# A change to a kernel

A Trainium2 kernel in Tile for eight cores. Each change is traced through the code before it is run; then its result is given, and at the end why.

## The inputs

From the reference program:

~~~python
D_MODEL = 1024
BATCH = 1
SEQ = 512
DEPTH = 2
N_MEM = 256
EPS = 1e-6
HEAD_DIM = 128
RET_HEADS = D_MODEL // (2 * HEAD_DIM)
RET_DK = HEAD_DIM
RET_DV = HEAD_DIM
RET_CHUNK = 128
ROPE_BASE = 10000.0
HG_HEADS = D_MODEL // (2 * HEAD_DIM)
HG_DK = HEAD_DIM
HG_DV = HEAD_DIM
HG_CHUNK = 64
F_FLOOR = 1e-6
DSA_HEADS = D_MODEL // HEAD_DIM
DSA_HD = HEAD_DIM
DSA_BRANCHES = ((128, 1), (512, 4), (2048, 16))
DSA_BLOCK = 128
REL_BUCKETS = 32
REL_MAX_DIST = 2048
XA_HEADS = 4
XA_HD = D_MODEL // XA_HEADS
D_FF = ((8 * D_MODEL // 3 + 127) // 128) * 128
CONV_W = 3
N_EVEN = (DEPTH + 1) // 2
N_ODD = DEPTH // 2
EV_SIZES = (RET_HEADS * RET_DK, RET_HEADS * RET_DK, RET_HEADS * RET_DV, RET_HEADS * RET_DV,
            HG_HEADS * HG_DK, HG_HEADS * HG_DK, HG_HEADS * HG_DV, HG_HEADS * HG_DV)
EV_IN = sum(EV_SIZES)
EV_OUT = RET_HEADS * RET_DV + HG_HEADS * HG_DV
OD_IN = 3 * DSA_HEADS * DSA_HD
OD_OUT = DSA_HEADS * DSA_HD
~~~

The reference program's inputs, by name, type and shape, before any split over the cores:

~~~text
x: bfloat16 [1, 512, 1024]
mem: bfloat16 [1, 256, 1024]
mix_norm_g: bfloat16 [2, 1024]
ev_w_in: bfloat16 [1, 1024, 4096]
ev_ret_norm_g: bfloat16 [1, 4, 128]
ev_hg_norm_g: bfloat16 [1, 4, 128]
hg_lb_logits: bfloat16 [3, 512]
ev_w_out: bfloat16 [1, 1024, 1024]
od_w_in: bfloat16 [1, 1024, 3072]
od_q_norm_g: bfloat16 [1, 128]
od_k_norm_g: bfloat16 [1, 128]
rel_bias: bfloat16 [32, 8]
od_w_out: bfloat16 [1, 1024, 1024]
xa_norm_g: bfloat16 [2, 1024]
xa_mem_norm_g: bfloat16 [2, 1024]
xa_w_q: bfloat16 [2, 1024, 1024]
xa_w_kv: bfloat16 [2, 1024, 2048]
xa_q_norm_g: bfloat16 [2, 256]
xa_k_norm_g: bfloat16 [2, 256]
xa_w_o: bfloat16 [2, 1024, 1024]
ffn_norm_g: bfloat16 [2, 1024]
ffn_w_in: bfloat16 [2, 1024, 5632]
ffn_conv_w: bfloat16 [2, 3, 2816]
ffn_conv_b: bfloat16 [2, 2816]
ffn_w_out: bfloat16 [2, 2816, 1024]
~~~

## The kernel

This version passes the check below. Parts that the changes do not touch are left out, as marked.

~~~python
import contextlib
import math
import numpy as np
import ml_dtypes
import concourse.bass as bass
from concourse import mybir
BF = mybir.dt.bfloat16
F32 = mybir.dt.float32
H16 = mybir.dt.float16
U8 = mybir.dt.uint8
AF = mybir.ActivationFunctionType
OP = mybir.AluOpType
AX = mybir.AxisListType
GRP = [list(range(8))]
EPS = 1e-6
PARTS = ((0, 3), (3, 6), (6, 8))
PIECES = ((0, 2), (2, 4), (4, 8))
HTAG = {(0, 2): "hA", (2, 4): "hB", (4, 8): "hC", (0, 3): "hC", (3, 6): "hA", (6, 8): "hB"}
ALL = ("core_a", "core_b", "hbm")
LNEXP = "natural_log_exp_and_others"
GELU = "gelu_apprx_tanh_and_others"
def input_shard_spec():
    return {
        "ffn_w_out": (None, ALL, None),
        "ffn_conv_w": (None, None, ALL),
        "ffn_conv_b": (None, ALL),
        "rel_bias": (None, ALL),
    }
def _level_mats():
    t = np.arange(128)
    src, dst = t[:, None], t[None, :]
    mats = [(src > dst), (src <= dst)]
    for h in (64, 32, 16, 8):
        ref = (dst // (2 * h)) * 2 * h + h - 1
        first = dst <= ref
        mats.append(np.where(first, (src > dst) & (src <= ref), (src > ref) & (src <= dst)))
    c = (dst // 8) * 8 + 3
    mats.append(np.where(dst >= c, ((src > c) & (src <= dst)).astype(float), -((src > dst) & (src <= c)).astype(float)))
    mats.append(np.ones((128, 128)))
    return np.concatenate([m.astype(np.float32) for m in mats], axis=1)
def _masks():
    t = np.arange(128)
    s, q = t[:, None], t[None, :]
    out = []
    for h in (64, 32, 16, 8):
        same = (s // (2 * h)) == (q // (2 * h))
        out.append(same & ((s // h) % 2 == 0) & ((q // h) % 2 == 1))
    out.append(((s // 8) == (q // 8)) & (q >= s))
    full = np.stack([m.astype(np.uint8) for m in out[2:]], axis=1).reshape(128, 3, 4, 32)
    return np.stack([full[p, :, p // 32, :] for p in range(128)]).reshape(128, 96)
def _consts():
    bf = ml_dtypes.bfloat16
# ... lines 53 to 58 left out
    half = 64
    inv = (1.0 / (np.float32(10000.0) ** (np.arange(half, dtype=np.float32) / half))).astype(np.float32)
    ang = np.arange(512, dtype=np.float32)[None, :] * inv[:, None]
    cos = np.concatenate([np.cos(ang), np.cos(ang)], 0)
    sin = np.concatenate([np.sin(ang), np.sin(ang)], 0)
# ... lines 64 to 88 left out
    oh = oh[:, ::-1].copy().astype(bf)
    return cbf, typ, cen, pc, oh
class _InOrder:
    def __init__(self, tc, eng):
        self.tc, self.eng = tc, eng
    def __getattr__(self, name):
        fn = getattr(self.eng, name)
        def call(*a, **k):
            return self.tc.keep_in_program_order(fn(*a, **k))
        return call
def kernel(tc, ins, outs):
    nc = tc.nc
    V, S, P, T, Q = nc.vector, nc.scalar, nc.gpsimd, nc.tensor, nc.sync
# ... lines 102 to 108 left out
    bias_d = nc.dram_tensor("bias_scratch", [128, 640], H16)
# ... lines 110 to 119 left out
    ):
        def ps(shape, dt=F32):
            return psp.tile(shape, dt, name="psb", tag="psb")
# ... lines 123 to 125 left out
        def preload(name):
            tc.keep_in_program_order(S.preload_act_table_set(name))
        cb = cst.tile([128, 11 * 128], BF, name="cb")
        Q.dma_start(out=cb[:, 0:384], in_=cbf_d[:, 0:384])
        ident, ones, rotm = cb[:, 0:128], cb[:, 128:256], cb[:, 256:384]
        lm = lambda i, n=1: cb[:, 384 + 128 * i : 384 + 128 * (i + n)]
        xf = act.tile([128, 4, 1024], BF, name="xf", tag="C8")
        gpa = cst.tile([128, 128], BF, name="gpa")
        V.memset(gpa[:], 0.0)
        gpb = cst.tile([32, 128], BF, name="gpb")
        V.memset(gpb[:], 0.0)
        gp = cst.tile([128, 128], BF, name="gp")
# ... lines 138 to 145 left out
        evw = wts.tile([128, 8, 4, 128], BF, name="evw", tag="mixw")
        def load_evw(g):
            Q.dma_start(
                out=evw[:, :, g, :],
                in_=ins["ev_w_in"][0].rearrange("(k p) c -> p k c", p=128)[:, :, bass.ds((pid // 4) * 2048 + g * 512 + head4, 128)],
            )
# ... lines 152 to 156 left out
        pc = cst.tile([128, 4], F32, name="pc")
        Q.dma_start(out=pc[:], in_=pc_d[bass.ds(pid, 1), :, :].rearrange("o p c -> (o p) c"))
        isret, ishg, gamma, kscale = (pc[:, i : i + 1] for i in range(4))
        memi = act.tile([128, 1024], BF, name="memi", tag="m4")
        Q.dma_start(out=memi[:], in_=ins["mem"][0][bass.ds((pid % 2) * 128, 128), :])
        load_evw(2)
        cs = cst.tile([128, 2, 512], F32, name="cs")
# ... lines 164 to 166 left out
        def load_kv(l):
            t = act.tile([128, 8, 2, 256], BF, name="kvw%d" % l, tag="B8" if l else "kvw0")
            for j in range(2):
                load(t[:, :, j, :], ins["xa_w_kv"][l].rearrange("(k p) c -> p k c", p=128)[:, :, bass.ds((pid // 2) * 256 + 1024 * j, 256)])
            return t
        chain = []
        def load1(out, in_):
            ld = Q.dma_start(out=out, in_=in_)
            tc.add_manual_dep(ld.ins, chain[-2].ins.name, mybir.DependencyInfo(mybir.DependencyClass.Sync, mybir.DependencyReason.DATA), reason="pace")
        def load(out, in_, after=None):
            ld = Q.dma_start(out=out, in_=in_)
            prev = after if after is not None else (chain[-2] if len(chain) > 1 else None)
            if prev is not None:
                tc.add_manual_dep(ld.ins, prev.ins.name, mybir.DependencyInfo(mybir.DependencyClass.Sync, mybir.DependencyReason.DATA), reason="pace")
            chain.append(ld)
            return ld
        kvw0 = load_kv(0)
        cen = cst.tile([128, 128], F32, name="cen")
        load1(cen[:], cen_d[bass.ds(pid // 4, 1), :, :].rearrange("o p c -> (o p) c"))
        msk = cst.tile([128, 3, 32], U8, name="msk")
        load1(msk[:], msk_d[:, :].rearrange("p (a b) -> p a b", a=3))
        mx_t = act.tile([128, 4096], BF, name="mx_t", tag="C8")
        mT0 = mx_t[:, 0:2048].rearrange("p (j k m) -> p j k m", j=2, k=8)
        mT1 = per.tile([128, 8, 128], H16, name="mT1")
        xin = mx_t[0:64, 3072:4096]
        load1(xin, ins["x"][0][bass.ds(pid * 64, 64), :])
        epsc = cst.tile([128, 1], F32, name="epsc")
        V.memset(epsc[:], EPS)
        onec = cst.tile([128, 1], F32, name="onec")
        V.memset(onec[:], 1.0)
        onesf = cst.tile([128, 128], F32, name="onesf")
        P.memset(onesf[:], 1.0)
        identf = cst.tile([128, 128], F32, name="identf")
        P.tensor_copy(identf[:], ident)
        identh = cst.tile([128, 128], H16, name="identh")
        P.tensor_copy(identh[:], ident)
        rotf = cst.tile([128, 128], F32, name="rotf")
        P.tensor_copy(rotf[:], rotm)
        def load_sq(src, nm, after=None):
            t = wts.tile([128, 8, 1024], BF, name=nm, tag=nm)
            for j in range(2):
                load(t[:, 4 * j : 4 * j + 4, :], src[512 * j : 512 * j + 512, :].rearrange("(k p) c -> p k c", p=128), after)
            return t
        def load_ffn(l, after=None):
            wi = wts.tile([128, 8, 2, 352], BF, name="ffi", tag="ffi")
            for j in range(2):
                load(wi[:, :, j, :], ins["ffn_w_in"][l].rearrange("(k p) c -> p k c", p=128)[:, :, bass.ds(pid * 352 + 2816 * j, 352)], after)
            wo = wts.tile([128, 3, 1024], BF, name="ffo", tag="ffo")
            load(wo[:, 0:2, :], ins["ffn_w_out"][l, 0:256, :].rearrange("(k p) c -> p k c", p=128), after)
            load(wo[0:96, 2, :], ins["ffn_w_out"][l, 256:352, :], after)
            return wi, wo
        wout0 = load_sq(ins["ev_w_out"][0], "wout")
        wq0 = load_sq(ins["xa_w_q"][0], "wq")
        FT = ((0, 128), (128, 128), (256, 96))
# ... lines 221 to 227 left out
        oh = cst.tile([34, 640], BF, name="oh")
        load1(oh[:], oh_d[:, :])
        rb = cst.tile([32, 1], BF, name="rb")
        load1(rb[:], ins["rel_bias"][:, :])
        ffw0 = load_ffn(0)
        def exchange(dst, src, **kw):
            with tc.collective(replica_groups=GRP, shared_outs=[dst], sems=1) as cc:
                (r,) = cc.sems
                inc = cc.remote_dma_broadcast_einops(dst, src, remote_sem=r, **kw)
                cc.wait_inc(r, inc, acquire=[dst])
        def exchange_all(pairs, **kw):
            with tc.collective(replica_groups=GRP, shared_outs=[d for d, _ in pairs], sems=len(pairs)) as cc:
                incs = [cc.remote_dma_broadcast_einops(d, s_, remote_sem=r, **kw) for (d, s_), r in zip(pairs, cc.sems)]
                for (d, _), r, inc in zip(pairs, cc.sems, incs):
                    cc.wait_inc(r, inc, acquire=[d])
        def gather(dst, src):
            exchange(dst, src, repeat="R p f -> S p R f")
        def alltoall(dst, src):
            exchange(dst, src, rearrange="R p S f -> S p R f")
        GA = cst.tile([128, 128], F32, name="GA")
# ... lines 248 to 250 left out
        G = cst.tile([128, 128], F32, name="G")
        gcol = lambda base, l: G[:, base + 8 * l : base + 8 * l + 8]
        def rstd(out, psrc, n, eps_ap=None):
            if out.dtype == F32:
                t = out
            else:
                t = tmp.tile(list(out.shape), F32, name="lnv", tag="lnv", bufs=1)[:]
            S.activation(t, psrc, AF.Ln, bias=epsc[0 : out.shape[0], :], scale=1.0 / n)
            S.activation(out, t, AF.Exp, scale=-0.5)
        def stats(sq, T=T):
            pss = ps([128, 64])
            for k in range(8):
                T.matmul(pss[:], lhsT=ones, rhs=sq[:, k, :], start=k == 0, stop=k == 7)
            lv = tmp.tile([128, 64], F32, name="lv", tag="lv")
            rs = tmp.tile([128, 64], F32, name="rs", tag="rs")
            inv = tmp.tile([128, 64], F32, name="inv", tag="inv")
            S.activation(lv[:], pss[:], AF.Ln, bias=epsc[:], scale=1.0 / 1024)
            S.activation(rs[:], lv[:], AF.Exp, scale=-0.5)
            S.activation(inv[:], lv[:], AF.Exp, scale=0.5)
            return rs, inv
        class Norm:
            def __init__(self, g, pieces=PIECES, e2=False):
                self.g, self.pieces, self.e2 = g, pieces, e2
            def start(self, prev):
                self.prev = prev
                self.grs = tmp.tile([128, 8, 64], F32, name="grs", tag="a5", bufs=1)
                P.tensor_mul(self.grs[:], self.g.unsqueeze(2).to_broadcast([128, 8, 64]), prev[0][:].unsqueeze(1).to_broadcast([128, 8, 64]))
                self.h = tmp.tile([128, 8, 64], H16, name="h", tag="a3")
                self.sq = tmp.tile([128, 8, 64], BF, name="sq", tag="a1")
            def half(self, a, b):
                c = slice(a, b)
                V.tensor_mul(self.h[:, c, :], xT[:, c, :], self.grs[:, c, :])
                S.activation(self.sq[:, c, :], xT[:, c, :], AF.Square)
            def finish(self, T=T):
                self.st = stats(self.sq, T)
                return self.st
            def alloc(self):
                self.hts = [act.tile([128, b - a, 8, 64], H16, name="hT%d" % a, tag=HTAG[a, b], bufs=1) for a, b in self.pieces]
                self.n = 96 if self.e2 else 64
                self.rb = act.tile([128, 8, self.n], F32, name="rb", tag="rbc")
                self.dsts = [t[:] for t in self.hts] + [self.rb[:]]
                self.incs = {}
                return self.dsts
            def pay(self):
                rs, inv = self.finish()
                pay = self.payload = tmp.tile([128, self.n], F32, name="pay", tag="pay", bufs=1)
                V.tensor_mul(pay[:, 0:64], rs[:], self.prev[1][:])
                if self.e2:
                    iv = tmp.tile([128, 64], F32, name="iv", tag="iv", bufs=1)
                    V.tensor_mul(iv[:], inv[:], self.prev[0][:])
                    V.scalar_tensor_tensor(pay[:, 64:96].bitcast(BF), iv[:], 128 * EPS, iv[:], OP.mult, OP.mult)
            def send(self, cc, sems, i):
                if i < len(self.pieces):
                    a, b = self.pieces[i]
                    src, pat = self.h[:, a:b, :], "R p k t -> S p k R t"
                else:
                    src, pat = self.payload[:], "R p f -> S p R f"
                self.incs[i] = cc.remote_dma_broadcast_einops(self.dsts[i], src, remote_sem=sems[i], repeat=pat)
            def wait(self, cc, sems, i):
                cc.wait_inc(sems[i], self.incs[i], acquire=[self.dsts[i]])
            def last(self, cc, sems):
                m = len(self.pieces)
                self.wait(cc, sems, 0)
                self.send(cc, sems, m)
                for i in range(1, m + 1):
                    self.wait(cc, sems, i)
            def gather(self):
                dsts = self.alloc()
                self.pay()
                with tc.collective(replica_groups=GRP, shared_outs=dsts, sems=len(dsts)) as cc:
                    for i in range(len(self.pieces)):
                        self.send(cc, cc.sems, i)
                    self.last(cc, cc.sems)
            def hk(self, k):
                for t, (a, b) in zip(self.hts, self.pieces):
                    if a <= k < b:
                        return t[:, k - a]
        xT = per.tile([128, 8, 64], F32, name="xT")
        def warm(h, w, n):
            for _ in range(n):
                pw = ps([64, 512])
                T.matmul(pw[:, 0:352], lhsT=h, rhs=w, start=True, stop=True)
        ss = act.tile([128, 4], F32, name="ss")
        for i in range(4):
            jk = tmp.tile([128, 1024], BF, name="jk", tag="b1")
# ... lines 336 to 339 left out
        rtok = act.tile([128, 4], F32, name="rtok")
        rstd(rtok[:], ss[:], 1024)
        dg4 = tmp.tile([128, 4, 128], F32, name="dg4", tag="b2")
        P.tensor_mul(dg4[:], identf[:].unsqueeze(1).to_broadcast([128, 4, 128]), rtok[:].unsqueeze(2).to_broadcast([128, 4, 128]))
        hx = act.tile([128, 2, 8, 512], BF, name="hx", tag="hx")
# ... lines 345 to 351 left out
        def finish_dsts():
            for i, (a, b) in enumerate(PARTS):
                fins.append(act.tile([64, 8, (b - a) * 128], BF, name="fin%d" % i, tag=("A8", "B8", "m4")[i]))
            return [f[:] for f in fins]
        def finish_tail(cc, sems, total):
            own, incs = [], []
            def add(a, b, p):
                xo = act.tile([128, b - a, 64], BF, name="xo%d" % a)
                V.tensor_add(xo[:], xT[:, a:b, :], p[:])
                return xo
            def turn(xo):
                n = xo.shape[1]
                pt = ps([64, n, 128], BF)
                for k in range(n):
                    TI.transpose(pt[:, k, :], xo[:, k, :], ident)
                own.append(act.tile([64, n * 128], BF, name="own%d" % len(own)))
                S.copy(own[-1][:], pt[:].rearrange("p a b -> p (a b)"))
            def send(i):
                incs.append(cc.remote_dma_broadcast_einops(fins[i][:], own[i][:], remote_sem=sems[i], repeat="R p f -> S p R f"))
            turn(add(*total(0)))
            x1 = add(*total(1))
            send(0)
            x2 = add(*total(2))
            turn(x1)
            turn(x2)
            send(1)
            send(2)
            for i, (a, b) in enumerate(PARTS):
                cc.wait_inc(sems[i], incs[i], acquire=[fins[i][:]])
                (Q if i % 2 else S).dma_start(
                    out=outs[0][0][:, 128 * a : 128 * b].rearrange("(r t) d -> t r d", r=8),
                    in_=fins[i][:],
                )
        last_mm = [None]
        def proj_tok(w, hT):
            p = ps([128, 4, 128])
            for i in range(4):
                for k in range(8):
                    T.matmul(p[:, i, :], lhsT=hT(k)[:, 2 * i : 2 * i + 2, :].rearrange('p r t -> p (r t)'), rhs=w(k), start=k == 0, stop=k == 7)
            return p
        def proj_x(w):
            p = ps([128, 512])
            for k in range(8):
                for j in range(2):
                    T.matmul(p[:], lhsT=w(k), rhs=hx[:, j, k, :], start=k == 0 and j == 0, stop=k == 7 and j == 1)
            return p
        V0, S0, T0 = V, S, T
        V, S, T = (_InOrder(tc, e) for e in (V0, S0, T0))
        pk = ps([128, 512])
        def k_mm(ks):
            for k in ks:
                for j in range(2):
                    T.matmul(pk[:], lhsT=evw[:, k, 1, :], rhs=hx[:, j, k, :], start=k == 0 and j == 0, stop=k == 7 and j == 1)
# ... lines 405 to 411 left out
        rbt = act.tile([128, 512], F32, name="rbt")
# ... lines 413 to 416 left out
        GB = cst.tile([128, 8], F32, name="GB")
        V.tensor_copy(GB[:], pgb[:, 0:8])
        lbe = cst.tile([128, 3], F32, name="lbe")
        lmx = cst.tile([128, 1], F32, name="lmx")
        V.reduce_max(lmx[:], GB[:, 2:5], AX.X, negate=True)
        lsum = cst.tile([128, 1], F32, name="lsum")
        S.activation(lbe[:], GB[:, 2:5], AF.Exp, bias=lmx[:], accum_out=lsum[:])
        z0 = tmp.tile([128, 512], F32, name="z0", tag="b1")
        z1 = act.tile([128, 512], F32, name="z1")
        def sigm(e, zz, t):
            V.tensor_scalar(t, zz, -80.0, None, OP.max)
            S.activation(e, t, AF.Exp, scale=-1.0)
            S.activation(e, e, AF.Ln, bias=onec[:])
            S.activation(e, e, AF.Exp, scale=-1.0)
        f = act.tile([128, 512], F32, name="f", tag="f")
        V.tensor_mul(z0[:], pk[:], rbf)
        sigm(f[:], z0[:], z0[:])
        kb = act.tile([128, 512], F32, name="kb", tag="kb")
        V.tensor_copy(kb[:], pk[:])
        t1k = tmp.tile([128, 512], F32, name="t1k", tag="b1")
        V.tensor_mul(t1k[:], pk[:], cs[:, 0, :])
        lrc = cst.tile([128, 1], F32, name="lrc")
        V.reciprocal(lrc[:], lsum[:])
        lb = cst.tile([128, 1], F32, name="lb")
        V.tensor_mul(lb[:], lbe[:, 0:1], lrc[:])
        lbv = cst.tile([128, 1], F32, name="lbv")
        V.scalar_tensor_tensor(lbv[:], lb[:], ishg, isret, OP.mult, OP.add)
        c1 = cst.tile([128, 1], F32, name="c1")
        V.tensor_scalar(c1[:], lbv[:], -1.0, 1.0, OP.mult, OP.add)
        pq = proj_x(lambda k: evw[:, k, 0, :])
        fm = act.tile([128, 512], F32, name="fm", tag="fm")
        V.tensor_scalar(f[:], f[:], c1[:], lbv[:], OP.mult, OP.add)
# ... lines 449 to 451 left out
        gng = cst.tile([128, 1], F32, name="gng")
        V.tensor_mul(gng[:], GB[:, 1:2], ishg)
        gn = cst.tile([128, 1], F32, name="gn")
# ... lines 455 to 458 left out
        qb = act.tile([128, 512], F32, name="qb", tag="qb")
        S.copy(qb[:], pq[:])
        lf = act.tile([128, 4, 128], F32, name="lf", tag="fm")
        S.activation(lf[:], pf[:], AF.Ln)
        kx = act.tile([128, 512], F32, name="kx", tag="kx")
        qx = act.tile([128, 512], F32, name="qx", tag="qx")
        t1q = tmp.tile([128, 512], F32, name="t1q", tag="b1")
# ... lines 466 to 470 left out
        lhi = act.tile([128, 4, 128], BF, name="lhi")
        V.tensor_copy(lhi[:], lf[:])
        llo = act.tile([128, 4, 128], BF, name="llo")
# ... lines 474 to 479 left out
        F = wts.tile([128, 8, 512], F32, name="F", tag="wo")
        def logdec(p, mats):
            for i in range(4):
                terms = [(i, mats[i])]
                if mats is L256 and i in (0, 3):
                    terms.append(((1, 7) if i == 0 else (2, 7)))
                n = 2 * len(terms)
                c = 0
                for (src, mt) in terms:
                    for l in (lhi, llo):
                        T.matmul(p[:, i, :], lhsT=l[:, src, :], rhs=lm(mt), start=c == 0, stop=c == n - 1)
                        c += 1
        L256 = (0, 0, 1, 1)
        vt = act.tile([128, 4, 128], F32, name="vt", tag="vt")
        def level(l):
            h = (256, 128, 64, 32, 16, 8)[l]
            p = ps([128, 4, 128])
            logdec(p, L256 if l == 0 else ((0, 1, 0, 1) if l == 1 else (l,) * 4))
            S.activation(p[:], p[:], AF.Exp)
            n = 256 // h
            for half, src in ((0, kx), (1, qx)):
                rs = lambda a: a.rearrange("p (b u t) -> p b u t", b=n, u=2)[:, :, half, :]
                V.tensor_mul(rs(F[:, l, :]), rs(p[:].rearrange("p a b -> p (a b)")), rs(src[:]))
        pv = ps([128, 4, 128])
        def v_mm(ts):
            for i in ts:
                for k in range(8):
                    for j in range(2):
                        T.matmul(pv[:, i, :], lhsT=hx[:, j, k, 128 * i : 128 * i + 128], rhs=evw[:, k, 2, :], start=k == 0 and j == 0, stop=k == 7 and j == 1)
        level(0)
        level(1)
# ... lines 511 to 523 left out
        STD = act.tile([128, 4, 128], F32, name="STD")
        P.memset(STD[:], 0.0)
        STX = act.tile([128, 2, 256], F32, name="STX", tag="qb")
        STY = act.tile([128, 2, 128], F32, name="STY")
# ... lines 528 to 547 left out
        for kk in range(2):
# ... lines 549 to 551 left out
            for l in range(2):
# ... lines 553 to 555 left out
                else:
                    mg = tmp.tile([128, 4, 128], F32, name="mg", tag="b2")
# ... lines 558 to 560 left out
        STC = act.tile([128, 4, 32], F32, name="STC")
# ... lines 562 to 578 left out
        for i in range(4):
            S.activation(vt[:, i, :], pv[:, i, :], AF.Copy, scale=rtok[:, i : i + 1])
        V.tensor_mul(z1[:], pgt[:], rbf)
        gs = act.tile([128, 512], F32, name="gs", tag="gs")
        z2 = tmp.tile([128, 512], F32, name="z2", tag="b1")
        sigm(gs[:], z1[:], z2[:])
        poh = [ps([128, 256]) for _ in range(2)]
        po = lambda t: poh[t // 2][:, 128 * (t % 2) : 128 * (t % 2) + 128]
        stb = {
            (0, 0): STD[:, 0, :], (0, 1): STY[:, 0, :], (0, 2): STX[:, 0, 0:128], (0, 3): STX[:, 0, 128:256],
# ... lines 589 to 591 left out
        def pv_mm(po, vt, blk, order=(0, 1, 2, 3)):
            for t in order:
                for i in range(t + 1):
                    T.matmul(po(t), lhsT=vt[:, i, :], rhs=blk(i, t), start=i == 0, stop=i == t)
        pv_mm(po, vt, lambda i, t: stb[(i, t)])
        ob = act.tile([128, 512], F32, name="ob", tag="kb")
        osq = act.tile([128, 512], F32, name="osq", tag="qb")
        yg = act.tile([128, 512], F32, name="yg", tag="f")
        rso = act.tile([128, 512], F32, name="rso", tag="fm")
        y0 = act.tile([128, 512], F32, name="y0", tag="kx")
        ys = act.tile([128, 8, 2, 64], BF, name="ys", tag="vt")
# ... lines 603 to 620 left out
            T.matmul(pss[i][:], lhsT=onesf[:], rhs=osq[:, hs[i]], start=True, stop=True)
        V.tensor_copy(xT[:], px[:])
        for i in range(2):
            rstd(rso[:, hs[i]], pss[i][:], 128)
        for i in range(2):
            V.tensor_mul(y0[:, hs[i]], yg[:, hs[i]], rso[:, hs[i]])
            S.copy(ys[:, 4 * i : 4 * i + 4, 0, :], y0v[:, 4 * i : 4 * i + 4, :])
        for i in range(2):
            V.tensor_sub(ys[:, 4 * i : 4 * i + 4, 1, :], y0v[:, 4 * i : 4 * i + 4, :], ys[:, 4 * i : 4 * i + 4, 0, :])
        V, S, T = V0, S0, T0
        yr = per.tile([128, 8, 2, 64], BF, name="yr0", tag="yr0")
        alltoall(yr[:].rearrange("p r j t -> p r (j t)"), ys[:].rearrange("p s j t -> p s (j t)"))
        mss = act.tile([128, 1], F32, name="mss")
        mrs = per.tile([128, 1], F32, name="mrs")
        msq = tmp.tile([128, 1024], BF, name="msq", tag="b1")
        S.activation(msq[:], memi[:], AF.Square, accum_out=mss[:])
        rstd(mrs[:], mss[:], 1024)
        dg = tmp.tile([128, 128], F32, name="dg", tag="dg")
        V.tensor_scalar(dg[:], identf[:], mrs[:], None, OP.mult)
        mrb = per.tile([128, 128], F32, name="mrb")
        SI, VI, TI = (_InOrder(tc, e) for e in (S, V, T))
        def kv_own(l, kvw):
            src = [mT0[:, 0], mT0[:, 1]] if l == 0 else [mT1]
            ns = len(src)
            gk = cst.tile([128, 2], F32, name="gk%d" % l)
            V.scalar_tensor_tensor(gk[:], GA[:, 37 + 2 * l : 39 + 2 * l], 1.0 / 16.0, GA[:, 41 + 2 * l : 43 + 2 * l], OP.mult, OP.mult)
            pks = [ps([128, 256]) for _ in range(2)]
            def mmk(T):
                for e in range(2):
                    for k in range(8):
                        for j, m_ in enumerate(src):
                            T.matmul(pks[0][:, 128 * e : 128 * e + 128], lhsT=kvw[:, k, 0, 128 * e : 128 * e + 128], rhs=m_[:, k, :], start=k == 0 and j == 0, stop=k == 7 and j == ns - 1)
            def mmv(T):
                for k in range(8):
                    for j, m_ in enumerate(src):
                        T.matmul(pks[1][:], lhsT=m_[:, k, :], rhs=kvw[:, k, 1, :], start=k == 0 and j == 0, stop=k == 7 and j == ns - 1)
                SI.activation(ov, pks[1][:], AF.Copy, scale=mrs[:])
            pmr = ps([128, 2, 128])
            mmk(T if l == 0 else TI)
            if l == 0:
                T.matmul(pmr[:, 0, :], lhsT=onesf[:], rhs=dg[:], start=True, stop=True)
                V.tensor_copy(mrb[:], pmr[:, 0, :])
            kr = tmp.tile([128, 2, 128], F32, name="kr", tag="kr", bufs=1)
            nk = 256 if l == 0 else 128
            own = act.tile([128, nk + 128], F32, name="kvo%d" % l, tag="kvo")
            ok = own[:, 0:nk] if l == 0 else own[:, 0:nk].bitcast(H16)
            ov = own[:, nk : nk + 128].bitcast(H16)
            sq = tmp.tile([128, 2, 128], F32, name="ksq", tag="ksq", bufs=1)
            def post():
                V.tensor_mul(kr[:], pks[0][:].rearrange("p (e m) -> p e m", e=2), mrb[:].unsqueeze(1).to_broadcast([128, 2, 128]))
                V.tensor_mul(sq[:], kr[:], kr[:])
            if l == 0:
                post()
                mmv(T)
            ka = per.tile([128, 8, nk + 128], F32, name="kva%d" % l)
            def norm():
                if l:
                    post()
                for e in range(2):
                    _InOrder(tc, T).matmul(pmr[:, 1, :], lhsT=onesf[:], rhs=sq[:, e, :], start=e == 0, stop=e == 1)
                rk = tmp.tile([128, 128], F32, name="rk", tag="dg")
                SI.activation(rk[:], pmr[:, 1, :], AF.Ln, bias=epsc[:], scale=1.0 / 256)
                SI.activation(rk[:], rk[:], AF.Exp, scale=-0.5)
                for e in range(2):
                    V.scalar_tensor_tensor(ok[:, 128 * e : 128 * e + 128], kr[:, e, :], gk[:, e : e + 1], rk[:], OP.mult, OP.mult)
            def send():
                gather(ka[:], own[:])
                kk = ka[:, :, 0:nk] if l == 0 else ka[:, :, 0:nk].bitcast(H16)
                return kk, ka[:, :, nk : nk + 128].bitcast(H16)
            return norm, send, lambda: mmv(TI)
        kv0 = kv_own(0, kvw0)
        kvr = {}
        def mid_out():
            kv0[0]()
            kvr[0] = kv0[1]()
        gate = []
        def outproj(w, srcs, after, mid=None):
            pp = [ps([128, 4, 64]) for _ in range(2)]
            for kh in range(2):
                if kh and mid:
                    mid()
                for d in range(8):
                    for k in range(4 * kh, 4 * kh + 4):
                        for j, src in enumerate(srcs):
                            mm = T.matmul(pp[d // 4][:, d % 4, :], lhsT=w[:, k, 128 * d : 128 * d + 128], rhs=src(k), start=k + j + d % 4 == 0, stop=k == 7 and d % 4 == 3 and j == len(srcs) - 1)
                            if kh + d + k + j == 0:
                                gate.append(mm)
                    if kh and d % 4 == 3:
                        add_part(d - 3, d + 1, pp[d // 4], after)
        def add_part(a, b, p, after):
            V.tensor_add(xT[:, a:b, :], xT[:, a:b, :], p[:])
            after(a, b)
        def xprep(l):
            xg = tmp.tile([128, 8, 64], F32, name="xg", tag="a5", bufs=1)
            h = tmp.tile([128, 2, 8, 64], BF, name="h2", tag="a6", bufs=1)
            g = gcol(16, l)
            def half(a, b):
                c = slice(a, b)
                V.tensor_mul(xg[:, c, :], xT[:, c, :], g[:, c].unsqueeze(2).to_broadcast([128, b - a, 64]))
                S.copy(h[:, 0, c, :], xg[:, c, :])
                V.tensor_sub(h[:, 1, c, :], xg[:, c, :], h[:, 0, c, :])
            return half, lambda: h
        prep = xprep(0)
        outproj(wout0, [lambda k: yr[:, k, 0, :], lambda k: yr[:, k, 1, :]], prep[0], mid_out)
        ka0, va0 = kvr[0]
        ph.close()
        act = tc.sbuf_pool(name="phb", bufs=1, reuse_waits="tile")
        act = ph.enter_context(act)
        def xattn(l, wq, wo, ks, va, prep, nxt):
            hi = l == 0
            hs = [prep[1]()[:, j] for j in range(2)] if hi else [prep.h[:]]
            DT = F32 if hi else H16
            pq = [ps([128, 4, 64]) for _ in range(2)]
            pn = ps([128, 2])
            qT = tmp.tile([128, 8, 64], DT, name="qT", tag="a7" if hi else "a4", bufs=1 if hi else 2)
            sq = tmp.tile([128, 8, 64], F32 if hi else BF, name="sqq", tag="a5" if hi else "a1", bufs=1 if hi else 2)
            ec = tmp.tile([128, 1], F32, name="ec", tag="ec")
            pe_ = ps([128, 1])
            def eps_mm():
                for hh in range(2):
                    for k in range(8):
                        TI.matmul(pe_[64 * hh : 64 * hh + 64, :], lhsT=sqx[:, k, :], rhs=ones[:, 0:1], start=k == 0, stop=k == 7)
                V.tensor_scalar(ec[:], pe_[:], EPS / 1024, EPS * EPS, OP.mult, OP.add)
            if hi:
                sqx = tmp.tile([128, 8, 64], BF, name="sqx", tag="a1")
                S.activation(sqx[:], xT[:], AF.Square)
            nj = len(hs)
            for kh, j in [(a, b) for a in range(2) for b in range(nj)]:
                last = kh and j == nj - 1
                if last and hi:
                    eps_mm()
                elif last:
                    st = prep.finish(TI)
                    iv2 = tmp.tile([128, 64], F32, name="iv2", tag="iv", bufs=1)
                    VI.tensor_mul(iv2[:], st[1][:], prep.prev[0][:])
                    VI.tensor_mul(iv2[:], iv2[:], iv2[:])
                for c in range(8):
                    for k in range(4 * kh, 4 * kh + 4):
                        mm = TI.matmul(pq[c // 4][:, c % 4, :], lhsT=wq[:, k, 128 * c : 128 * c + 128], rhs=hs[j][:, k, :], start=k + j + c % 4 == 0, stop=k == 7 and c % 4 == 3 and j == nj - 1)
                        if kh + c + k + j == 0:
                            last_mm[0] = mm
                    if last and c % 4 == 3:
                        cc = slice(c - 3, c + 1)
                        S.copy(qT[:, cc, :], pq[c // 4][:])
# ... lines 765 to 768 left out
            def score(hp):
                sc = ps([128, 256])
                for hh in range(2):
                    for m in range(2):
                        for e in range(2):
                            T.matmul(
                                sc[64 * hh : 64 * hh + 64, 128 * m : 128 * m + 128],
                                lhsT=qT[:, 4 * hp + 2 * hh + e, :],
                                rhs=ks[:, 4 * hp + 2 * hh + m, 128 * e : 128 * e + 128],
                                start=e == 0, stop=e == 1,
                            )
                scs.append(sc)
# ... lines 781 to 785 left out
            rq = tmp.tile([128, 2], F32, name="rq", tag="rq")
            if not hi:
                for hh in range(2):
                    TI.matmul(pe_[64 * hh : 64 * hh + 64, :], lhsT=iv2[:], rhs=onesf[:, 0:1], start=True, stop=True)
                VI.tensor_scalar(ec[:], pe_[:], EPS / 128, None, OP.mult)
            S.activation(rq[:], pn[:], AF.Ln, bias=ec[:], scale=1.0 / 256)
# ... lines 792 to 794 left out
            mx = tmp.tile([128, 2], F32, name="mx", tag="mx")
            nb = tmp.tile([128, 2], F32, name="nb", tag="nb")
            pe = tmp.tile([128, 2, 256], F32, name="pe", tag="b2")
            den = tmp.tile([128, 2], F32, name="den", tag="den")
            rd = tmp.tile([128, 2], F32, name="rd", tag="rd")
            pnm = tmp.tile([128, 2, 256], H16, name="pnm", tag="a2")
            PT = tmp.tile([128, 2, 2, 128], H16, name="PT", tag="a3")
            oT = tmp.tile([128, 8, 64], H16, name="oT", tag="a4")
# ... lines 803 to 807 left out
            for hp in range(2):
# ... lines 809 to 812 left out
                for m in range(2):
                    TI.transpose(pt[:, m, :], pnm[:, hp, 128 * m : 128 * m + 128], identh[:])
                V.tensor_copy(PT[:, hp], pt[:])
                if hi and hp == 0:
                    st = stats(sqx, TI)
            for hp in range(2):
                pov = ps([128, 4, 64])
# ... lines 820 to 825 left out
            if hi:
                bias_out(pbt)
            outproj(wo, [lambda k: oT[:, k, :]], nxt.half)
        def ffn(l, wi, wo, prep, nxt, dsts, tail):
            prep.gather()
            hT, rb = prep.hk, prep.rb
            warm(prep.h[:, 0, :], wi[:, 0, 0, :], 6)
            if nxt:
                nxt.start(prep.st)
            preload(GELU)
            a = act.tile([128, 3, 512], BF, name="ffa", tag="m4b")
            ge = act.tile([128, 3, 512], F32, name="ge", tag="A8")
            cw = lambda f, n, j: G[0:n, 79 + 8 * f + 3 * l + j : 80 + 8 * f + 3 * l + j]
            rbf = rb[:].rearrange("p r t -> p (r t)")
            pgs = [ps([128, 512]) for _ in FT]
            for a_, b_ in PIECES:
                for f, (o, n) in enumerate(FT):
                    for k in range(a_, b_):
                        mm = TI.matmul(pgs[f][0:n, :], lhsT=wi[:, k, 0, o : o + n], rhs=hT(k), start=k == 0, stop=k == 7)
                        if f + k == 0:
                            gate.append(mm)
            us = [None] * 3
            def g_scale(f):
                n = FT[f][1]
                pg = pgs[f]
                VI.tensor_mul(pg[0:n, :], pg[0:n, :], rbf[0:n, :])
                u = us[f] = tmp.tile([128, 512], F32, name="u", tag=("b1", "b1", "b2")[f])
                S.activation(u[0:n, :], pg[0:n, :], AF.Identity, bias=G[0:n, 85 + 8 * f + l : 86 + 8 * f + l], scale=cw(f, n, 2))
            def g_conv(f):
                n = FT[f][1]
                pg, u = pgs[f], us[f]
                VI.scalar_tensor_tensor(u[0:n, 1:512], pg[0:n, 0:511], cw(f, n, 1), u[0:n, 1:512], OP.mult, OP.add)
                VI.scalar_tensor_tensor(u[0:n, 2:512], pg[0:n, 0:510], cw(f, n, 0), u[0:n, 2:512], OP.mult, OP.add)
                S.activation(ge[0:n, f, :], u[0:n, :], AF.Gelu_apprx_tanh)
                P.tensor_mul(ge[0:n, f, :], ge[0:n, f, :], rbf[0:n, :])
# ... lines 861 to 866 left out
            for f, (o, n) in enumerate(FT):
                pu = ps([128, 512])
                for k in range(8):
                    TI.matmul(pu[0:n, :], lhsT=wi[:, k, 1, o : o + n], rhs=hT(k), start=k == 0, stop=k == 7)
                VI.tensor_mul(a[0:n, f, :], pu[0:n, :], ge[0:n, f, :])
            preload(LNEXP)
            rcvs, pairs = [], []
            for i, (c0, c1) in enumerate(PARTS):
                nd = c1 - c0
                snd = act.tile([128, 8, nd, 64], BF, name="snd%d" % i, tag="snd%d" % i)
# ... lines 877 to 883 left out
                    (V.tensor_copy if (c0 + d) % 2 else S.copy)(snd[:, :, d, :], pd[d][:])
                rcv = act.tile([128, 8, nd, 64], BF, name="rcv%d" % i, tag="rcv%d" % i)
                pairs.append((rcv[:].rearrange("p r d t -> p r (d t)"), snd[:].rearrange("p s d t -> p s (d t)")))
                rcvs.append(rcv)
            more = dsts()
            with tc.collective(replica_groups=GRP, shared_outs=[d for d, _ in pairs] + more, sems=len(pairs) + len(more)) as cc:
                incs = [cc.remote_dma_broadcast_einops(d, s_, remote_sem=r, rearrange="R p S f -> S p R f") for (d, s_), r in zip(pairs, cc.sems)]
                def total(i):
                    cc.wait_inc(cc.sems[i], incs[i], acquire=[pairs[i][0]])
                    c0, c1 = PARTS[i]
                    p = ps([128, c1 - c0, 64])
                    for r in range(8):
                        TI.matmul(p[:], lhsT=ident, rhs=rcvs[i][:, r, :, :], start=r == 0, stop=r == 7)
                    return c0, c1, p
                tail(cc, cc.sems[len(pairs) :], total)
        late = {}
        def load_wo0():
            w = load_sq(ins["xa_w_o"][0], "wo", last_mm[0])
            late["kvw1"] = load_kv(1)
            odw = wts.tile([128, 8, 3, 128], BF, name="odw", tag="mixw")
            def odl(j, after=None):
                load(odw[:, :, j, :], ins["od_w_in"][0].rearrange("(k p) c -> p k c", p=128)[:, :, bass.ds(pid * 128 + 1024 * j, 128)], after)
            late["odl"] = odl
            odl(0)
            late["odw"] = odw
            return w
        def mid0():
            norm, send, mv = kv_own(1, late["kvw1"])
            late["kv"] = mv, send
            return norm
        def bias_mm():
            rbb = cst.tile([34, 128], BF, name="rbb")
            V.memset(rbb[:], 1.0)
            V.tensor_copy(rbb[0:32, :], rb[:].to_broadcast([32, 128]))
            pb = [ps([128, n]) for n in (512, 128)]
            for p, o, n in zip(pb, (0, 512), (512, 128)):
                T.matmul(p[:], lhsT=rbb[:], rhs=oh[:, o : o + n], start=True, stop=True)
            return pb
        def bias_out(pb):
            fb = act.tile([128, 640], H16, name="fb", tag="ef")
            VI.tensor_copy(fb[:, 0:512], pb[0][:])
            VI.tensor_copy(fb[:, 512:640], pb[1][:])
            Q.dma_start(out=bias_d[:, :], in_=fb[:])
        nf0 = Norm(gcol(48, 0))
        xattn(0, wq0, load_wo0, ka0, va0, prep, nf0)
        nm1 = Norm(GA[:, 8:16], PARTS, True)
        def tail0(cc, sems, total):
            add_part(*total(0), nm1.half)
            norm = mid0()
            nm1.send(cc, sems, 0)
            add_part(*total(1), nm1.half)
            add_part(*total(2), nm1.half)
            nm1.send(cc, sems, 1)
            nm1.send(cc, sems, 2)
            nm1.pay()
            norm()
            nm1.last(cc, sems)
        ffn(0, *ffw0, nf0, nm1, nm1.alloc, tail0)
        for j in (1, 2):
            late["odl"](j, gate[2])
        BT = cst.tile([128, 512], H16, name="BT")
        load(BT[:], bass.AP(bias_d, 128, [[639, 128], [1, 512]]), gate[2])
        wout1 = load_sq(ins["od_w_out"][0], "wout", gate[2])
        wq1 = wts.tile([128, 8, 1024], BF, name="wq", tag="wq")
        def load_wq1(j, after):
            load(wq1[:, 4 * j : 4 * j + 4, :], ins["xa_w_q"][1][512 * j : 512 * j + 512, :].rearrange("(k p) c -> p k c", p=128), after)
        load_wq1(0, gate[2])
        hT, rb1 = nm1.hk, nm1.rb
        nx1 = Norm(gcol(16, 1))
        nx1.start(nm1.st)
        kv_v, kv_send = late["kv"]
        odw = late["odw"]
        e2t = tmp.tile([1, 8, 64], BF, name="e2t", tag="e2t", bufs=1)
        P.tensor_copy(e2t[:], rb1[0:1, :, 64:96].bitcast(BF))
        e2 = e2t[:].rearrange("p r t -> p (r t)")
        pk1, pq1, pv = ps([128, 512]), ps([128, 512]), ps([128, 4, 128])
        for a_, b_ in PARTS:
            for j, p in ((1, pk1), (0, pq1)):
                for k in range(a_, b_):
                    mm = TI.matmul(p[:], lhsT=odw[:, k, j, :], rhs=hT(k), start=k == 0, stop=k == 7)
        load_wq1(1, mm)
        wo1 = load_sq(ins["xa_w_o"][1], "wo", mm)
        sqk = tmp.tile([128, 512], BF, name="sqk", tag="a1")
        SI.activation(sqk[:], pk1[:], AF.Square)
        sqq = tmp.tile([128, 512], BF, name="sqq1", tag="a1")
        SI.activation(sqq[:], pq1[:], AF.Square)
        qh = act.tile([128, 512], H16, name="qh", tag="qx")
        V.tensor_scalar(qh[:], pq1[:], G[:, 72:73], None, OP.mult)
        def v_proj(i):
            for k in range(8):
                TI.matmul(pv[:, i, :], lhsT=hT(k)[:, 2 * i : 2 * i + 2, :].rearrange("p r t -> p (r t)"), rhs=odw[:, k, 2, :], start=k == 0, stop=k == 7)
        pn1 = ps([128, 512])
        TI.matmul(pn1[:], lhsT=ones[0:1, :], rhs=e2, start=True, stop=False)
        TI.matmul(pn1[:], lhsT=ones, rhs=sqk[:], start=False, stop=True)
        v_proj(0)
        v_proj(1)
        pnq = ps([128, 4])
        for i in range(4):
            TI.matmul(pnq[:, i : i + 1], lhsT=sqq[:, 128 * i : 128 * i + 128], rhs=ones[:, 0:1], start=True, stop=False)
            TI.matmul(pnq[:, i : i + 1], lhsT=e2[:, 128 * i : 128 * i + 128], rhs=ones[0:1, 0:1], start=False, stop=True)
        v_proj(2)
        rk1 = tmp.tile([128, 512], F32, name="rk1", tag="b2")
        SI.activation(rk1[:], pn1[:], AF.Ln, scale=1.0 / 128)
        SI.activation(rk1[:], rk1[:], AF.Exp, scale=-0.5)
        rq1 = tmp.tile([128, 4], F32, name="rq1", tag="rq1")
        iq1 = tmp.tile([128, 4], F32, name="iq1", tag="iq1")
        lq1 = tmp.tile([128, 4], F32, name="lq1", tag="lq1")
# ... lines 991 to 993 left out
        kh1 = act.tile([128, 512], H16, name="kh1", tag="kx")
        VI.scalar_tensor_tensor(kh1[:], pk1[:], G[:, 73:74], rk1[:], OP.mult, OP.mult)
        dq = act.tile([128, 4, 128], H16, name="dq", tag="dq")
        for i in (3, 2, 1, 0):
            VI.tensor_scalar(dq[:, i, :], identf[:], iq1[:, i : i + 1], None, OP.mult)
        ex = act.tile([128, 4, 512], F32, name="ex", tag="A8")
        mx1 = tmp.tile([128, 4], F32, name="mx1", tag="mx1")
        nb1 = tmp.tile([128, 4], F32, name="nb1", tag="nb1")
        den1 = tmp.tile([128, 4], F32, name="den1", tag="den1")
        rd1 = tmp.tile([128, 4], F32, name="rd1", tag="rd1")
        ORD = (3, 2, 1, 0)
        for i in ORD:
            n = 128 * (i + 1)
            p = ps([128, n])
            TI.matmul(p[:], lhsT=qh[:, 128 * i : 128 * i + 128], rhs=kh1[:, 0:n], start=True, stop=False)
            TI.matmul(p[:], lhsT=dq[:, i, :], rhs=BT[:, 384 - 128 * i : 512], start=False, stop=True)
            VI.reduce_max(mx1[:, i : i + 1], p[:], AX.X, negate=True)
            VI.tensor_mul(nb1[:, i : i + 1], mx1[:, i : i + 1], rq1[:, i : i + 1])
            SI.activation(ex[:, i, 0:n], p[:], AF.Exp, bias=nb1[:, i : i + 1], scale=rq1[:, i : i + 1], accum_out=den1[:, i : i + 1])
        v_proj(3)
        kv_v()
        vh = act.tile([128, 4, 128], H16, name="vh")
        S.copy(vh[:], pv[:])
        PTs = act.tile([128, 4, 512], H16, name="PTs", tag="m4")
        for i in ORD:
            n = 128 * (i + 1)
            V.reciprocal(rd1[:, i : i + 1], den1[:, i : i + 1])
            en = tmp.tile([128, 512], H16, name="en", tag="a2")
# ... lines 1022 to 1026 left out
        po1 = [ps([128, 256]) for _ in range(2)]
        po = lambda t: po1[t // 2][:, 128 * (t % 2) : 128 * (t % 2) + 128]
        pv_mm(po, vh, lambda i, t: PTs[:, i, 128 * t : 128 * t + 128], ORD)
        yT = act.tile([128, 512], H16, name="yT1", tag="yT")
        V.tensor_copy(yT[:, 256:512], po1[1][:])
        S.copy(yT[:, 0:256], po1[0][:])
        yr1 = per.tile([128, 8, 64], H16, name="yr1", tag="yr0")
        alltoall(yr1[:], yT[:].rearrange("p (s t) -> p s t", s=8))
        ka1, va1 = kv_send()
        outproj(wout1, [lambda k: yr1[:, k, :]], nx1.half)
        ffw1 = load_ffn(1, gate[-1])
        nf1 = Norm(gcol(48, 1))
        xattn(1, wq1, lambda: wo1, ka1, va1, nx1, nf1)
        ffn(1, *ffw1, nf1, None, finish_dsts, finish_tail)
        ph.close()
~~~

## The check

Each version is built for the chip and then run in the instruction-level simulator with its race detector on. The run must end, and the outputs must be finite and agree with the reference within bounds. A version can fail by a data race, a semaphore race, a deadlock, NaN or inf, wrong values, a read of memory that it has not written, or a refusal by the build. The simulator fills memory that was never written with NaN and refuses most reads of bytes that still belong to an earlier tile. Tile gives a tile its slot at its first write; tiles of one tag take their slots in the order in which the code first writes them, while other ready work may be reordered; a deadlock over slots is found when the kernel is built. The race detector takes semaphore waits and drains, with what follows from them, as order. Queue order serves between TensorE's matmuls and transposes, except in the row-tile case below; on another engine it does not order a compute instruction's write after an earlier compute instruction's read, whatever the distance. It also counts as data races, when nothing orders them, two engines on one PSUM bank and 32-partition quadrant, reads included; two matmuls from different row tiles of one tiling mode into one bank and quadrant; and two Pool instructions in which different Q7 cores both read or both write the same 16 partitions, the cores being counted from each operand's start partition. A wait on an engine's compute instruction covers its earlier compute instructions. Most reads of SBUF or PSUM bytes last written under another tensor's name are refused, padding included.

## Change 1, to the kernel above

~~~diff
--- before.py
+++ after.py
@@ -291,8 +291,8 @@
                 self.dsts = [t[:] for t in self.hts] + [self.rb[:]]
                 self.incs = {}
                 return self.dsts
-            def pay(self):
-                rs, inv = self.finish()
+            def pay(self, T=T):
+                rs, inv = self.finish(T)
                 pay = self.payload = tmp.tile([128, self.n], F32, name="pay", tag="pay", bufs=1)
                 V.tensor_mul(pay[:, 0:64], rs[:], self.prev[1][:])
                 if self.e2:
@@ -645,8 +645,8 @@
             gk = cst.tile([128, 2], F32, name="gk%d" % l)
             V.scalar_tensor_tensor(gk[:], GA[:, 37 + 2 * l : 39 + 2 * l], 1.0 / 16.0, GA[:, 41 + 2 * l : 43 + 2 * l], OP.mult, OP.mult)
             pks = [ps([128, 256]) for _ in range(2)]
-            def mmk(T):
-                for e in range(2):
+            def mmk(T, es=(0, 1)):
+                for e in es:
                     for k in range(8):
                         for j, m_ in enumerate(src):
                             T.matmul(pks[0][:, 128 * e : 128 * e + 128], lhsT=kvw[:, k, 0, 128 * e : 128 * e + 128], rhs=m_[:, k, :], start=k == 0 and j == 0, stop=k == 7 and j == ns - 1)
@@ -656,7 +656,7 @@
                         T.matmul(pks[1][:], lhsT=m_[:, k, :], rhs=kvw[:, k, 1, :], start=k == 0 and j == 0, stop=k == 7 and j == ns - 1)
                 SI.activation(ov, pks[1][:], AF.Copy, scale=mrs[:])
             pmr = ps([128, 2, 128])
-            mmk(T if l == 0 else TI)
+            mmk(T if l == 0 else TI, (0, 1) if l == 0 else (0,))
             if l == 0:
                 T.matmul(pmr[:, 0, :], lhsT=onesf[:], rhs=dg[:], start=True, stop=True)
                 V.tensor_copy(mrb[:], pmr[:, 0, :])
@@ -675,7 +675,11 @@
             ka = per.tile([128, 8, nk + 128], F32, name="kva%d" % l)
             def norm():
                 if l:
+                    mmk(TI, (1,))
                     post()
+                    return
+                norm2()
+            def norm2():
                 for e in range(2):
                     _InOrder(tc, T).matmul(pmr[:, 1, :], lhsT=onesf[:], rhs=sq[:, e, :], start=e == 0, stop=e == 1)
                 rk = tmp.tile([128, 128], F32, name="rk", tag="dg")
@@ -687,7 +691,7 @@
                 gather(ka[:], own[:])
                 kk = ka[:, :, 0:nk] if l == 0 else ka[:, :, 0:nk].bitcast(H16)
                 return kk, ka[:, :, nk : nk + 128].bitcast(H16)
-            return norm, send, lambda: mmv(TI)
+            return norm, send, lambda: mmv(TI), norm2
         kv0 = kv_own(0, kvw0)
         kvr = {}
         def mid_out():
@@ -908,8 +912,8 @@
             late["odw"] = odw
             return w
         def mid0():
-            norm, send, mv = kv_own(1, late["kvw1"])
-            late["kv"] = mv, send
+            norm, send, mv, norm2 = kv_own(1, late["kvw1"])
+            late["kv"] = mv, send, norm2
             return norm
         def bias_mm():
             rbb = cst.tile([34, 128], BF, name="rbb")
@@ -928,6 +932,8 @@
         xattn(0, wq0, load_wo0, ka0, va0, prep, nf0)
         nm1 = Norm(GA[:, 8:16], PARTS, True)
         def tail0(cc, sems, total):
+            for j in (1, 2):
+                late["odl"](j, gate[2])
             add_part(*total(0), nm1.half)
             norm = mid0()
             nm1.send(cc, sems, 0)
@@ -935,12 +941,21 @@
             add_part(*total(2), nm1.half)
             nm1.send(cc, sems, 1)
             nm1.send(cc, sems, 2)
-            nm1.pay()
             norm()
-            nm1.last(cc, sems)
+            nm1.wait(cc, sems, 0)
+            late["qk"] = qk = ps([128, 512]), ps([128, 512])
+            qk_mm(qk, 1, *PARTS[0])
+            nm1.pay(TI)
+            qk_mm(qk, 0, *PARTS[0])
+            late["kv"][2]()
+            nm1.send(cc, sems, 3)
+            for i in range(1, 4):
+                nm1.wait(cc, sems, i)
+        def qk_mm(qk, j, a, b):
+            for k in range(a, b):
+                mm = TI.matmul(qk[j][:], lhsT=late["odw"][:, k, j, :], rhs=nm1.hk(k), start=k == 0, stop=k == 7)
+            return mm
         ffn(0, *ffw0, nf0, nm1, nm1.alloc, tail0)
-        for j in (1, 2):
-            late["odl"](j, gate[2])
         BT = cst.tile([128, 512], H16, name="BT")
         load(BT[:], bass.AP(bias_d, 128, [[639, 128], [1, 512]]), gate[2])
         wout1 = load_sq(ins["od_w_out"][0], "wout", gate[2])
@@ -951,16 +966,16 @@
         hT, rb1 = nm1.hk, nm1.rb
         nx1 = Norm(gcol(16, 1))
         nx1.start(nm1.st)
-        kv_v, kv_send = late["kv"]
+        kv_v, kv_send, _ = late["kv"]
         odw = late["odw"]
         e2t = tmp.tile([1, 8, 64], BF, name="e2t", tag="e2t", bufs=1)
         P.tensor_copy(e2t[:], rb1[0:1, :, 64:96].bitcast(BF))
         e2 = e2t[:].rearrange("p r t -> p (r t)")
-        pk1, pq1, pv = ps([128, 512]), ps([128, 512]), ps([128, 4, 128])
-        for a_, b_ in PARTS:
-            for j, p in ((1, pk1), (0, pq1)):
-                for k in range(a_, b_):
-                    mm = TI.matmul(p[:], lhsT=odw[:, k, j, :], rhs=hT(k), start=k == 0, stop=k == 7)
+        pq1, pk1 = qk = late["qk"]
+        pv = ps([128, 4, 128])
+        for a_, b_ in PARTS[1:]:
+            for j in (1, 0):
+                mm = qk_mm(qk, j, a_, b_)
         load_wq1(1, mm)
         wo1 = load_sq(ins["xa_w_o"][1], "wo", mm)
         sqk = tmp.tile([128, 512], BF, name="sqk", tag="a1")
~~~

### Trace

1. Hunks in order.
 - `pay(self, T=T)`: passes an engine wrapper to `finish` and `stats`; PSUM tile `pss`.
 - `mmk(T, es=(0, 1))`: head halves of `pks[0]` become selectable.
 - `mmk(..., (0,))` for `l == 1`: only columns 0:128 of `pks[0]` are written at `kv_own`.
 - `norm` / `norm2`: for l = 1, `norm` does e = 1 and `post()`; `norm2` holds the `pmr` sum, `rk` (tag "dg") and `ok`.
 - The return tuple gains `norm2`; `mid0` stores it as `late["kv"][2]`.
 - `tail0`: the `odl(1)` and `odl(2)` loads move in; `last` is unrolled; `late["qk"]` takes two "psb" tiles; k = 0..2 of the Q and K projections run before the payload send.
 - `qk_mm` is new; the `odl` loop after `ffn` goes.
 - Layer 1: takes the banks from `late["qk"]` and loops over `PARTS[1:]`.

2. Do names and arities hold? `kv0 = kv_own(0, kvw0)` is used only as `kv0[0]()` and `kv0[1]()`, so a fourth element does no harm. `kv_v, kv_send, _ = late["kv"]` unpacks three, matching `mv, send, norm2`. `norm2` is bound before `norm` is called. `qk_mm` is defined after `tail0` but before `ffn(0, ...)` calls it, and `late["odw"]` was set in `load_wo0`. The default `T=T` in `pay` binds the plain engine, so `gather`'s `self.pay()` passes that through as before.

3. Is layer 0's key path still whole? `mid_out` calls `kv0[0]()`; with `l` = 0 the branch is skipped and `norm2()` runs the old body. `mmk` gets (0, 1), and `post()` runs in `kv_own`. Same work, same order.

4. Layer 1, `pks[0]`: is either half lost? The e = 0 group runs k = 0..7, closed by `stop=k == 7`. Later `mmk(TI, (1,))` has a start at k = 0. The Trainium skill (PSUM) states that `first_mm` clears bits over the whole 2 KiB bank but not the data. The e = 0 half (bytes 0:512) keeps its finished sum, and the e = 1 half (512:1024) overwrites and then accumulates. `post()` reads both halves only after the second call. Nothing reads the unwritten half in between.

5. Layer 1, `pmr`: `norm2` writes `pmr[:, 1, :]` with e = 0, 1 and `SI` reads only that part. `sq` and `kr` come from `post()`, inside `norm()`, which `tail0` calls before `late["kv"][2]()`. `ok` is written before `kv_send()` gathers `own`; `ov` still comes from `kv_v()`, also before the gather. `kr` and `ksq` have one buffer each, and layer 0's readers ended long before, so no slot cycle arises there.

6. Are `odl(1)` and `odl(2)` able to run inside the collective? `gate` receives entry 0 from `outproj(wout0)`, entry 1 from layer 0's `outproj(wo, ...)`, and entry 2 from `ffn` at `f + k == 0`. `tail` is called after that loop, so `gate[2]` exists. The target is the same `odw` tile whose `odl(0)` already took the "mixw" slot. j = 1 fills columns at `pid * 128 + 1024` and j = 2 at `+ 2048`, as before. The new readers in `qk_mm` are issued after both loads, so Tile puts the DMA completion before the matmul. `finish_tail` also issues ordinary DMAs inside its collective. Later loads carry an explicit `after`, so the changed `chain` feeds no new pacing.

7. Does `qk_mm(qk, 1, *PARTS[0])` read arrived data? `nm1.wait(cc, sems, 0)` precedes it and acquires `dsts[0]`, the (0, 3) tile. `hk(0)`, `hk(1)` and `hk(2)` each fall in `0 <= k < 3`, so only that tile is touched. Pieces (3, 6) and (6, 8) are read after `for i in range(1, 4)` has waited on 1, 2 and the payload. `total` uses the same pattern: wait with acquire, then TensorE reads inside the collective.

8. The two accumulation groups by hand. Bank `qk[1]`: k = 0 start, 1, 2 in `tail0`; then 3, 4, 5; then 6, 7 with stop. Bank `qk[0]` is the same with `odw[:, k, 0, :]`. Each output is 512 fp32, exactly one bank, and each tile has its own bank, so the starts in `pss` (64 columns), `pmr` and the other projection cannot clear its bits. No k is skipped or repeated: `PARTS[0]` plus `PARTS[1:]` covers 0..7. `pq1, pk1 = qk` gives index 0 to Q and 1 to K, agreeing with `qk[j]`.

9. Can an open group survive the end of a collective? `outproj` in layer 0 opens `pp` in kh = 0, runs `mid_out` with its whole gather, and closes at kh = 1. The new group crosses a boundary in like fashion, and its two tiles stay live until `sqk`, `qh` and `kh1` read them.

10. PSUM slots: can "psb" run dry? The pool's depth is in left-out lines. First writes in code order: total 0, `pks[0]`, total 1, total 2, `qk[1]`, `pss`, `qk[0]`, `pmr`. Even counting all of these at once gives eight, the number of banks, and the earlier ones are released by readers already issued: `add_part` frees the totals, `post()` frees `pks[0]`, `stats` frees `pss`, and the `rk` activation frees `pmr`. None of those readers needs a later slot. After the collective, only `qk` remains of these, where the old code allocated `pk1` and `pq1` anyway. `pks[1]` takes its slot only at `kv_v()`. No cycle is visible.

11. Does program order on TensorE create a deadlock? With `pay(TI)`, the order is mmk e = 1, `qk_mm` for K, the `stats` matmuls, `qk_mm` for Q, the `pmr` sum. The payload now waits behind a matmul that needs semaphore 0 full. That semaphore needs every core's `send(0)`, issued after total 0 alone, and sends 1 and 2 precede the wait too. No core's send 0 depends on another core's payload, so eight cores stepping alike cannot close a ring. Previously `last` also waited on 0 before sending index 3; that order is retained, and each semaphore keeps one increment source and one wait.

12. Bank conflicts or row-tile conflicts? All new matmuls contract 128 partitions into 128 output partitions, so no separate row tiles share a bank. `S` reads `pss` while TensorE writes `qk[0]`, a different bank. `V` reads `pks[0]` in `post()` while TensorE works on `qk[1]`, again another bank.

13. Are `payload` and `st` ready? `send(cc, sems, 3)` follows `pay(TI)`, which writes `pay[:, 0:64]` and the `e2` part 64:96. `nx1.start(nm1.st)` uses the value set by `finish`. The tail of `rb` is read by `e2t` after wait 3. `mm` from the last `qk_mm(qk, 0, 6, 8)` gates `load_wq1(1, mm)`.

14. Weighing: no step ends in a fault. The riskiest new access is the early read of `nm1.hk(0..2)` inside the open collective, closed by `nm1.wait(cc, sems, 0)` with its acquire. The residual doubt is PSUM slots around `qk`, whose pool depth is unprinted, and step 10's releases answer it. The forecast is that the version passes.

Verdict before the run: it passes the check (chance of passing: 86 in 100).

### Result

The version passed the check.

## Why change 1 passed

A near version read memory that it had not written, or went out of bounds:

~~~text
concourse.bass_interp.WorkerFailure: Worker process crashed during simulation: 1 (exit code 1), 2 (exit code 1), 3 (exit code 1), 7 (exit code 1), 8 (exit code 1)
Worker 1 raised RuntimeError: Attempt to read data for sbuf tensor odw_1124 (id: 103) accessed memory that's potentially conflicting with
- evw_132 (line 146, id: 11)
(The other workers' errors are in this exception's `raised`, and on stderr.)
~~~

From that version to this one:

~~~diff
--- before.py
+++ after.py
@@ -933,4 +933,6 @@
         nm1 = Norm(GA[:, 8:16], PARTS, True)
         def tail0(cc, sems, total):
+            for j in (1, 2):
+                late["odl"](j, gate[2])
             add_part(*total(0), nm1.half)
             norm = mid0()
@@ -955,6 +957,4 @@
             return mm
         ffn(0, *ffw0, nf0, nm1, nm1.alloc, tail0)
-        for j in (1, 2):
-            late["odl"](j, gate[2])
         BT = cst.tile([128, 512], H16, name="BT")
         load(BT[:], bass.AP(bias_d, 128, [[639, 128], [1, 512]]), gate[2])
~~~

The change moves the first reads of `odw` into `tail0`: `qk_mm(qk, 1, *PARTS[0])` reads `odw[:, k, 1, :]` for k = 0, 1, 2 before `ffn` returns. `odw` and `evw` share tag "mixw". Only `odl(0)` runs in `load_wo0`, so the j = 1 and j = 2 parts are unwritten until their own loads.

What keeps this right is the loop `for j in (1, 2): late["odl"](j, gate[2])` as the first statement of `tail0`, ahead of every `qk_mm` call. `gate[2]` already exists, because `ffn` appends it before it calls `tail`. Tile then orders the matmul after the load that precedes it in code.

The near version has the loop after `ffn(0, ...)`, so `qk_mm` was issued with no earlier write of j = 1. Its message names a read of `odw_1124` that conflicts with `evw_132`, the earlier tile. The message does not name the instruction; likely it is the first j = 1 matmul. The deciding rule, from the check as stated and from the message, is that most reads of bytes that still belong to an earlier tile are refused, this one among them. The j = 2 part has its first reader in `v_proj`, after `ffn`.

The early `hk(0..2)` reads are held by the acquire in `nm1.wait(cc, sems, 0)`.

On a chip. No chip run of this version is shown, and a pass in the simulator leaves that open.

The trace in hindsight. Step 6 decided it: "The new readers in `qk_mm` are issued after both loads", with `gate[2]` shown to exist. Step 14 instead ranked the `hk(0..2)` read as riskiest; the near run shows that the load order was the tight spot.

Step 11 is false in "Previously `last` also waited on 0 before sending index 3; that order is retained". As called here, `cc.wait_inc` executes nothing and holds no engine; later accesses to the acquired buffer wait. The old payload was therefore not held by semaphore 0. The new one is, because the `stats` matmuls follow `qk_mm` in program order through `TI`. The absence of a ring still follows from send 0 needing no payload. Step 7 makes the same slip where the loop `for i in range(1, 4)` "has waited on 1, 2 and the payload": the loop holds nothing, and the reads of pieces (3, 6) and (6, 8) wait for semaphores 1 and 2 through their own acquires, not for the payload, which is enough.

Step 10 rests on an unprinted pool depth; the pass settles that doubt for the build.

To carry over. When a matmul moves earlier than the code that loads its weights, check each slice that it reads: the load must stand before it in program order, above all where the tile reuses another tile's tag.
